# A change to a kernel

A Trainium2 kernel in raw Bass. Each change is traced through the code before it is run; then its result is given, and at the end why.

## The inputs

From the reference program:

~~~python
D_MODEL = 2048
BATCH = 1
SEQ = 256
DEPTH = 1
DEC_BATCH = 8
DEC_SEQ = 16
PAST_LEN = 256
CHUNK = 64
N_META = 16
H_ATT = 4
DQK_ATT = 128
DV_ATT = 256
H_M = 4
DQK_M = 128
DV_M = 256
D_FF = 4 * D_MODEL
N_BUCKETS = 32
MAX_DISTANCE = 128
Q_BLOCK = 128
M_BLOCK = 64
EPS = 1e-6
NEG = -1e30
ATT_QK = H_ATT * 2 * DQK_ATT
ATT_V = H_ATT * DV_ATT
M_QK = H_M * DQK_M
M_V = H_M * DV_M
N_IN = 2 * ATT_QK + ATT_V + 2 * M_QK + M_V + 2 * H_M + M_V
kernel_name = 'hymba_diffattn_mlstm_stream_step'
_drawn_inputs = setup_inputs
def setup_inputs(seed: int = 0) -> dict:
    key = jax.random.key(seed)
    ks = jax.random.split(key, 32)
    f32 = jnp.float32
    def nrm(k, shape, s):
        return s * jax.random.normal(k, shape, f32)
    return {
        'x_prompt': nrm(ks[0], (BATCH, SEQ, D_MODEL), 1.0),
        'x_sample': nrm(ks[1], (DEC_BATCH, DEC_SEQ, D_MODEL), 1.0),
        'cache_k': nrm(ks[2], (DEPTH, DEC_BATCH, PAST_LEN, H_ATT, 2 * DQK_ATT), 1.0),
        'cache_v': nrm(ks[3], (DEPTH, DEC_BATCH, PAST_LEN, H_ATT, DV_ATT), 1.0),
        'state_C': nrm(ks[4], (DEPTH, DEC_BATCH, H_M, DV_M, DQK_M), 1.0),
        'state_n': nrm(ks[5], (DEPTH, DEC_BATCH, H_M, DQK_M), 1.0),
        'state_m': nrm(ks[6], (DEPTH, DEC_BATCH, H_M), 1.0),
        'meta_tokens': nrm(ks[7], (N_META, D_MODEL), 1.0),
        'rel_bias': nrm(ks[8], (N_BUCKETS, H_ATT), 0.5),
        'norm1_g': 1.0 + nrm(ks[9], (DEPTH, D_MODEL), 0.02),
        'w_in': nrm(ks[10], (DEPTH, D_MODEL, N_IN), D_MODEL ** -0.5),
        'b_i': nrm(ks[11], (DEPTH, H_M), 0.1),
        'b_f': 3.0 + nrm(ks[12], (DEPTH, H_M), 0.1),
        'q_norm_g': 1.0 + nrm(ks[13], (DEPTH, DQK_ATT), 0.02),
        'k_norm_g': 1.0 + nrm(ks[14], (DEPTH, DQK_ATT), 0.02),
        'lambda_q1': nrm(ks[15], (DEPTH, DQK_ATT), 0.1),
        'lambda_k1': nrm(ks[16], (DEPTH, DQK_ATT), 0.1),
        'lambda_q2': nrm(ks[17], (DEPTH, DQK_ATT), 0.1),
        'lambda_k2': nrm(ks[18], (DEPTH, DQK_ATT), 0.1),
        'subln_g': 1.0 + nrm(ks[19], (DEPTH, DV_ATT), 0.02),
        'mnorm_g': 1.0 + nrm(ks[20], (DEPTH, M_V), 0.02),
        'w_out': nrm(ks[21], (DEPTH, D_MODEL, D_MODEL), D_MODEL ** -0.5),
        'norm2_g': 1.0 + nrm(ks[22], (DEPTH, D_MODEL), 0.02),
        'w_up': nrm(ks[23], (DEPTH, D_MODEL, D_FF), D_MODEL ** -0.5),
        'w_down': nrm(ks[24], (DEPTH, D_FF, D_MODEL), D_FF ** -0.5),
    }
def setup_inputs(seed=0):
    import zlib
    import numpy as np
    out = dict(_drawn_inputs(seed))
    spreads = {}
    factors = {'q_norm_g': 4.987, 'k_norm_g': 2.852, 'subln_g': 5.732, 'mnorm_g': 8.0, 'norm2_g': 3.436}
    for name, (base, spread) in spreads.items():
        noise = np.random.default_rng([zlib.crc32(name.encode()), seed]).standard_normal(out[name].shape)
        drawn = base * np.exp(spread * noise) if base else spread * noise
        out[name] = __import__('jax').numpy.asarray(drawn.astype(out[name].dtype))
    for name, factor in factors.items():
        out[name] = (out[name] * factor).astype(out[name].dtype)
    return out
~~~

## The kernel

This version passes the check below. Parts that the changes do not touch are left out, as marked.

~~~python
import math
from contextlib import ExitStack
import concourse.bass as bass
from concourse import mybir
P = 128
D = 2048
KT = D // P
SEQ, BD, TD, PAST, META = 256, 8, 16, 256, 16
CHUNK = 64
NH, DQ, DV = 4, 128, 256
DFF = 4 * D
NS = BD * TD
NPR = META + SEQ
TOK = NS + NPR
ROWS = (NS, P, P, NPR - 2 * P)
STARTS = (NPR, 0, P, 2 * P)
SAMPLE = slice(NPR, TOK)
LIVE = slice(META, TOK)
TAIL = ROWS[3]
# ... lines 20 to 24 left out
EPS = 1e-6
# ... lines 26 to 30 left out
ATT_SCALE = DQ ** -0.5
# ... lines 32 to 40 left out
T_OUT = 48
# ... lines 42 to 50 left out
    def add(self, key, bank):
        n = self.count.get(bank, 0)
        self.of[key] = (bank, n)
        self.count[bank] = n + 1
# ... lines 55 to 62 left out
    nk = keys_of(step)
    return [(at, min(P, nk - at)) for at in range(0, nk, P)]
# ... lines 65 to 73 stand in the diff
    return sorted(steps, key=lambda s: s[0])
def gate_plan():
    plan = [(n, "gate", n) for n in range(18)]
# ... lines 77 to 79 left out
def att_plan():
    plan = [(j // 2, "av", j) for j in range(8)] + [(2 * j + 1, "ko", j) for j in range(8)]
# ... lines 82 to 94 left out
def head_plan():
    last = 4 * (T_OUT - T_HEADS - 1)
    plan = [(FIRST_HEAD - 1, "enter", 0), (last + 1, "att_mix", 0), (last + 2, "att_mix", 1)]
# ... lines 98 to 104 stand in the diff
Y_STARTS = (NPR, META, META + P)
class Side:
# ... lines 107 to 116 left out
def plan_banks():
# ... lines 118 to 122 left out
    for _, what, n in GATE_PLAN:
# ... lines 124 to 130 left out
    for _, what, n in ATT_PLAN:
# ... lines 132 to 146 left out
    for _, what, h in HEAD_PLAN:
# ... lines 148 to 151 left out
        elif what == "scores":
            u.add(("sx", h), 3)
            u.add(("sy", h), 4)
        elif what == "states":
# ... lines 156 to 164 stand in the diff
            u.add(("cp", h), 0)
        elif what == "nout":
            u.add("nout", 1)
# ... lines 168 to 170 left out
def build(nc, x_prompt, x_sample, cache_k, cache_v, state_C, state_n, state_m, meta_tokens, rel_bias, norm1_g,
# ... lines 172 to 176 left out
    uses = plan_banks()
    with ctx:
        def sb(name, shape, dt=F32, scope=None):
            return (scope or ctx).enter_context(nc.sbuf_tensor(name, shape, dt))
        def sem(name):
            return ctx.enter_context(nc.semaphore(name))
# ... lines 183 to 185 left out
        gate_rows = nc.dram_tensor("gate_rows", [3, NH, TOK], F32).ap()
# ... lines 187 to 194 left out
        m1 = sb("m1", [P, 8, TOK])
        stage = sb("stage", [P, 4, TOK])
        with ExitStack() as s:
            gz = sb("gz", [P, 4 * NH * DV], scope=s)
# ... lines 199 to 205 stand in the diff
        ident = sb("ident", [P, P])
        ones = sb("ones", [P, P])
# ... lines 208 to 217 left out
        g_sub = sb("g_sub", [P, 2])
        g_m = sb("g_m", [P, NH * 2])
# ... lines 220 to 225 stand in the diff
        nlam = sb("nlam", [P, 1])
        st4 = sb("st4", [P, 6, 4])
# ... lines 228 to 238 left out
        with ExitStack() as s:
# ... lines 240 to 247 left out
            bias_p = sb("bias_p", [P, NH, sum(QKEYS)], scope=s)
            smx = sb("smx", [P, 4, 2], scope=s)
            ko = sb("ko", [P, 4, P], scope=s)
# ... lines 251 to 266 stand in the diff
            n_in = sb("n_in", [BD * NH, P], scope=s)
            nT = sb("nT", [P, BD, NH], scope=s)
            n_new = sb("n_new", [P, 9, NH], scope=s)
            n_out = sb("n_out", [9 * NH, P], scope=s)
            gmask = sb("gmask", [P, 2, P], scope=s)
# ... lines 272 to 278 left out
        bank = [ctx.enter_context(nc.psum_tensor(f"bank{i}", [P, 512], F32)) for i in range(5)]
        raw_landed = [sem(f"raw_landed{i}") for i in range(4)]
        hi_ready, lo_ready, w_used = sem("hi_ready"), sem("lo_ready"), sem("w_used")
# ... lines 282 to 285 left out
        def S(name):
            if name not in names:
                names[name] = sem(name)
            return names[name]
        def fill(e, key):
            b, n = uses[key]
            if n:
                e.wait_ge(free[b], n)
            return bank[b]
        def filled(ins, key):
            ins.then_inc(full[uses[key][0]], 1)
        def take(e, key):
            b, n = uses[key]
            e.wait_ge(full[b], n + 1)
            return bank[b]
        def taken(ins, key):
            ins.then_inc(free[uses[key][0]], 1)
        def read_out(e, *keys):
            for key in keys:
                b, n = uses[key]
                e.wait_ge(free[b], n + 1)
        def done(e, *keys):
            for key in keys:
                b, n = uses[key]
                e.wait_ge(full[b], n + 1)
# ... lines 311 to 319 left out
        def split_hi(e, pair, j, after=None):
# ... lines 321 to 328 left out
        def split_lo(e, pair, j, after=None):
# ... lines 330 to 336 left out
        def mm_tile(e, pair, j, hi, lo, before=None, after=None, at=slice(0, TOK), more=0, half_from=None):
# ... lines 338 to 359 left out
        def tile_done(e, pair, j, quarters=4):
            e.wait_ge(w_used, 8 * pair + 4 * j + quarters)
        def norm_squares(e, m, srcs, buf=0, ahead=0):
            if not (isinstance(m, int) and m == 0):
                e.wait_ge(S("n_summed"), m - ahead)
            for i, src in enumerate(srcs):
                last = e.activation(n_sq[:, buf + i], src, ACT.Square)
            last.then_inc(S("n_squared"), 1)
        def norm_sum(e, m, parts, buf=0):
            e.wait_ge(S("n_squared"), m + 1)
            if not (isinstance(m, int) and m == 0):
                e.wait_ge(S("n_meaned"), m)
            for i in range(parts):
                last = e.matmul(ssb[:, 0:TOK], ones[:], n_sq[:, buf + i], start=(i == 0), stop=(i == parts - 1))
            last.then_inc(S("n_summed"), 1)
        def norm_mean(e, m, width):
            e.wait_ge(S("n_summed"), m + 1)
            e.tensor_scalar(n_mean[:], ssb[:, 0:TOK], 1.0 / width, EPS, ALU.mult, ALU.add).then_inc(S("n_meaned"), 1)
        def norm_root(e, m):
            e.wait_ge(S("n_meaned"), m + 1)
            if not (isinstance(m, int) and m == 0):
                e.wait_ge(S("n_done"), m)
            e.activation(n_t[:], n_mean[:], ACT.Ln).then_inc(S("n_logged"), 1)
            e.wait_ge(S("n_logged"), m + 1)
            e.activation(n_y[:], n_t[:], ACT.Exp, scale=-0.5).then_inc(S("n_rooted"), 1)
            e.wait_ge(S("n_rooted"), m + 1)
            e.activation(n_t[:], n_y[:], ACT.Square).then_inc(S("n_y2"), 1)
        def norm_newton(e, m, scale=1.0):
            e.wait_ge(S("n_y2"), m + 1)
            e.scalar_tensor_tensor(n_t[:], n_t[:], -0.5 * scale, n_mean[:], ALU.mult, ALU.mult).then_inc(S("n_nwt"), 1)
            e.wait_ge(S("n_nwt"), 2 * m + 1)
            e.scalar_tensor_tensor(n_y[:], n_t[:], 1.5 * scale, n_y[:], ALU.add, ALU.mult).then_inc(S("n_nwt"), 1)
            e.wait_ge(S("n_nwt"), 2 * m + 2)
        def norm_apply(e, m, pairs):
# ... lines 394 to 400 stand in the diff
                return e.dma_start(out, in_).then_inc(S(name), 16)
            e.memset(ident[:], 0.0).then_inc(S("consts"), 1)
            e.memset(ones[:], 1.0).then_inc(S("consts"), 1)
# ... lines 404 to 434 left out
            for h in range(NH):
# ... lines 436 to 438 left out
                for i in range(2):
                    dma(bias_p[:, h, i * QKEYS[0]:i * QKEYS[0] + QKEYS[i]],
                        bass.AP(tensor=bias_rows.tensor, offset=at - META - P * i,
                                ap=[[SPAN - 1, P], [1, QKEYS[i]]]), "bias_in")
            dma(amask[:], attn_mask.rearrange("i p k -> p i k"), "bias_in")
# ... lines 444 to 451 stand in the diff
                dma(m_sample[0].rearrange("b h -> h b"), m_out[:, 0:BD], "m_stored")
                dma(m_prompt[0].rearrange("o h -> h o"), m_out[:, BD:BD + 1], "m_stored")
            read_out(e, *[("av", j) for j in range(8)])
# ... lines 455 to 458 left out
            for b in range(1, BD):
                done(e, ("kT", b - 1, 3))
                dma(kc[:], cache_k[0, b].rearrange("(a p) h n -> p a (h n)", p=P), "kc_in")
                if b >= 2:
                    done(e, ("o", b - 2))
                    dma(vc[:, b % 2], cache_v[0, b].rearrange("(a p) h n -> p a (h n)", p=P), f"vc_in{b % 2}")
            e.wait_ge(S("w_made"), len(STEPS))
# ... lines 466 to 472 stand in the diff
                dma(mvo[:, h % 2, 2 * x:2 * x + 2], mv_mo[8 * x + 2 * h:8 * x + 2 * h + 2].rearrange("a p t -> p a t"),
# ... lines 474 to 481 left out
            dma(cB[:], bass.AP(tensor=gate_rows.tensor, offset=0, ap=[[0, P], [TOK, NH], [1, TOK]]), "ml_in")
# ... lines 483 to 489 stand in the diff
            for h in range(NH):
                read_out(e, ("cn", h, 3))
# ... lines 492 to 505 left out
            e.wait_ge(S("n_done"), M_X2)
            for half in range(2):
                e.memset(n_y[:, half * TOK // 2:(half + 1) * TOK // 2], 0.0).then_inc(S("sq_added"), 1)
            with e.Fori(0, KT // 2) as i:
                for j in range(2):
                    e.wait_ge(S("x2_squared"), 2 * i + j + 1)
                    e.wait_ge(S("sq_added"), 2 * i + j + 2)
                    e.tensor_tensor(n_y[:, LIVE], n_y[:, LIVE], n_sq[:, j, LIVE], ALU.add).then_inc(S("sq_added"), 1)
# ... lines 514 to 593 left out
        def _(e):
# ... lines 595 to 659 left out
            def att_work():
                yield 0
                norm_root(e, M_AT - 1)
                for slot, what, n in ATT_PLAN:
# ... lines 664 to 687 left out
                    elif what == "exp":
                        nk = keys_of(step)
                        e.wait_ge(S("neg_max"), n + 1)
                        for c in range(2):
                            last = e.activation(s_sb[:, c, 0:nk], s_sb[:, c, 0:nk], ACT.Exp, bias=smx[:, 1, c:c + 1],
                                                accum_out=smx[:, 2, c:c + 1])
                        last.then_inc(S("p_made"), 1)
                    elif what == "turn":
# ... lines 696 to 700 left out
                        ins = e.activation(wT[:, n % 2, 0:len(wide)].rearrange("p a q -> p (a q)"),
                                           w[:, 0:len(wide) * P], ACT.Copy)
                        if len(wide) < len(parts):
                            x = len(wide)
                            ins = e.activation(wT[0:TAIL, n % 2, x], w[0:TAIL, x * P:(x + 1) * P], ACT.Copy)
                        taken(ins, ("w", step))
                    elif what == "out":
                        o = take(e, ("o", step))
                        if n < BD:
                            at = NPR + n * TD
                            ins = e.activation(zt[:, 0:8, at:at + TD],
                                               o[:, 3 * P:4 * P].rearrange("p (c q) -> p c q", q=TD), ACT.Copy)
                        else:
                            _, h, i = step
                            at = META + i * P
                            ins = e.activation(zt[:, 2 * h:2 * h + 2, at:at + P],
# ... lines 717 to 727 left out
            def head_work():
                for slot, what, h in HEAD_PLAN:
                    yield slot
                    vo = mvo[:, h % 2]
                    if what == "rows":
                        for half in range(2):
# ... lines 734 to 736 left out
                            e.activation(v_rows[:, 0:3, half * P:half * P + P],
                                         b[:, 0:3 * P].rearrange("p (r n) -> p r n", n=P), ACT.Copy)
                            ins = e.activation(v_rows[0:TAIL, 3, half * P:half * P + P], b[0:TAIL, 3 * P:4 * P],
                                               ACT.Copy)
# ... lines 741 to 758 stand in the diff
                        e.wait_ge(S(f"mo_in{h % 2}"), 16 * (h // 2 + 1))
                        e.activation(og_abs[:], vo[:, 2:4], ACT.Abs).then_inc(S("og_step"), 1)
                        e.wait_ge(S("og_step"), 3 * h + 1)
# ... lines 762 to 782 stand in the diff
            for t in range(T_HEADS, T_OUT2):
                split_hi(e, (t + 1) // 2, (t + 1) % 2, after=lambda q: side())
# ... lines 785 to 788 left out
            e.wait_ge(S("n_summed"), M_X2)
            with e.Fori(T_OUT2 // 2, T_MLP // 2) as p:
                for j in range(2):
                    def new_x(q):
                        if q % 2:
                            o = 4 * p + (2 * j + q // 2 - 2 * T_OUT2)
                            at = bass.ds(o, 1)
                            e.wait_ge(acc_free, 4 * p + (2 * j + q // 2 - T_OUT + 1))
                            e.wait_ge(S("sq_added"), o + 1)
                            e.activation(n_sq[:, q // 2:q // 2 + 1, LIVE], x2[:, at, LIVE],
                                         ACT.Square).then_inc(S("x2_squared"), 1)
                            e.activation(x2g_hi[:, at, LIVE], x2[:, at, LIVE], ACT.Copy,
                                         scale=g2[:, at]).then_inc(S("x2_hi_made"), 1)
# ... lines 802 to 809 left out
            def mlp_group(g, last):
                e.wait_ge(w_used, 4 * PER_GROUP * g + 4 * T_MLP)
                with e.Fori(0, KT // 2) as i:
                    for j in range(2):
                        split_hi(e, g * KT + i + (T_MLP // 2 + j), 1 - j)
                        e.wait_ge(S("u_made"), KT * g + 2 * i + j + 1)
                        e.activation(a_hi[:, bass.ds(2 * i + j, 1), LIVE], n_sq[:, j:j + 1, LIVE],
                                     ACT.Copy).then_inc(S("u_hi_made"), 1)
# ... lines 818 to 833 left out
        def _(e):
            tt, ts, stt = e.tensor_tensor, e.tensor_scalar, e.scalar_tensor_tensor
# ... lines 836 to 868 left out
            def scaled(p, j, out, scale=None):
                tile_done(e, p, j)
                a, r = (x.rearrange("p (o t) -> p o t", o=1) for x in (acc[j][:, 0:TOK], rstd_x[:]))
                if scale is None:
                    ins = tt(out, a, r, ALU.mult)
                else:
                    ins = stt(out, a, scale, r, ALU.mult, ALU.mult)
# ... lines 876 to 887 left out
            def gate(n):
# ... lines 889 to 895 left out
                elif n == 3:
                    e.wait_ge(S("f_moved"), 16)
                    step(ts(fpre[0:NH], fpre[0:NH], gate_b[:, 1:2], None, ALU.add))
                    stt(lf[0:NH], fpre[0:NH], -1.0, fpre[0:NH], ALU.mult, ALU.max).then_inc(S("f_abs"), 1)
# ... lines 900 to 919 left out
                elif n == 12:
# ... lines 921 to 923 left out
                    e.tensor_copy(m_out[:, 0:BD], per(mrow)[:, :, TD - 1]).then_inc(S("m_out_made"), 1)
                    e.tensor_copy(m_out[:, BD:BD + 1], mrow[0:NH, NPR - 1:NPR]).then_inc(S("m_out_made"), 1)
                elif n == 17:
# ... lines 927 to 932 stand in the diff
                    taken(e.tensor_copy(cols16[0:TAIL, 7], psum16[0:TAIL, 7]), "gcols")
            def gate_work():
                for slot, what, n in GATE_PLAN:
# ... lines 936 to 938 left out
                    elif what == "lam":
                        tt(lamp[:, 0:1], lamv[:, 0:1], lamv[:, 1:2], ALU.mult)
                        tt(lamp[:, 1:2], lamv[:, 2:3], lamv[:, 3:4], ALU.mult).then_inc(S("lam_prod"), 1)
# ... lines 942 to 962 left out
            e.tensor_copy(g_qk[:, 0:8], g_q[:].to_broadcast([P, 8])).then_inc(S("g_spread"), 1)
            e.tensor_copy(g_qk[:, 8:16], g_k[:].to_broadcast([P, 8])).then_inc(S("g_spread"), 1)
# ... lines 965 to 992 left out
            def link(ins):
                links[0] += 1
                ins.then_inc(chain, 1)
                e.wait_ge(chain, links[0])
            def scores(n, b):
# ... lines 998 to 1004 left out
                for c in range(2):
                    s_ = take(e, ("s", b, c))
                    ins = e.tensor_tensor_reduce(s_sb[:, c, 0:nk], s_[:, 0:nk], bias, ATT_SCALE, -3.0e38,
# ... lines 1008 to 1010 left out
                ts(smx[:, 1], smx[:, 0], -1.0, None, ALU.mult).then_inc(S("neg_max"), 1)
            def weights(n, b):
# ... lines 1013 to 1020 left out
                ins = stt(ws, s_sb[:, 1, 0:nk], smx[:, 3, 1:2], ws, ALU.mult, ALU.add)
                if n < BD:
# ... lines 1023 to 1025 left out
                    e.tensor_copy(w_new[:, n % 2, b * TD:(b + 1) * TD], w_sb[:, n % 2, PAST:KEYS]).then_inc(S("w_made"), 1)
                else:
# ... lines 1028 to 1034 stand in the diff
                    yield slot
                    if slot >= 1 and not normed:
# ... lines 1037 to 1075 left out
            def tile_out(t, q):
# ... lines 1077 to 1084 left out
                elif t >= T_OUT and q % 2:
# ... lines 1086 to 1088 left out
                    tt(x2[:, o, LIVE], acc[half][:, LIVE], stage[:, (o + 2) % 4, LIVE], ALU.add).then_inc(acc_free, 1)
# ... lines 1090 to 1096 left out
            stream(T_M, T_HEADS, side)
            def decay(h):
# ... lines 1099 to 1123 stand in the diff
                for r in range(2):
# ... lines 1125 to 1142 stand in the diff
                    half, b0 = i // 2, 4 * (i % 2)
                    for s_ in range(b0, b0 + 4):
                        ins = stt(C_rows[:, s_, half], C_rows[:, s_, half],
# ... lines 1146 to 1151 left out
                e.tensor_copy(C_pout[:].rearrange("p a d -> p (a d)"), b[:, 0:DV]).then_inc(S("Cp_made"), 1)
                tt(n_new[:, 0:BD, h], nT[:, :, h], iwB[:, h, TD - 1::TD], ALU.mult).then_inc(S("n_decayed"), 1)
                e.wait_ge(S("n_decayed"), h + 1)
                tt(n_new[:, 0:BD, h], n_new[:, 0:BD, h], b[:, DV:DV + BD], ALU.add)
                taken(e.tensor_copy(n_new[:, BD, h:h + 1], b[:, DV + BD:DV + BD + 1]), ("cp", h))
            def enter():
# ... lines 1158 to 1163 stand in the diff
                e.wait_ge(S("swm_made"), 1)
                read_out(e, "nT")
            def head_work():
                for slot, what, h in HEAD_PLAN:
                    yield slot
                    vo = mvo[:, h % 2]
# ... lines 1170 to 1176 left out
                    elif what == "rows":
# ... lines 1178 to 1181 left out
                        taken(e.tensor_copy(k_rows[0:TAIL, 3], b[0:TAIL, 3 * P:4 * P]), ("kn", h))
                    elif what == "decay":
# ... lines 1184 to 1205 stand in the diff
                            tt(a_lo[:, k, LIVE], vo[:, x, LIVE], a_hi[:, k, LIVE].bitcast(F32),
                               ALU.subtract).then_inc(S("mix_lo_made"), 1)
                    elif what == "nout":
                        b = take(e, "nout")
                        taken(e.tensor_copy(n_out[:], b[0:9 * NH, 0:P]), "nout")
# ... lines 1211 to 1213 left out
            with e.Fori(T_OUT2 // 2, T_MLP // 2) as p:
                for j in range(2):
                    def add_out(q):
                        if q % 2:
# ... lines 1218 to 1225 left out
                            stt(flat(x2g_lo), flat(x2), g2[:, at], flat(x2g_hi).bitcast(F32),
                                ALU.mult, ALU.subtract).then_inc(S("x2_lo_made"), 1)
# ... lines 1228 to 1272 left out
        def _(e):
            def mm(out, lhsT, rhs, start, stop):
                return e.matmul(out, lhsT, rhs, start=start, stop=stop, skip_group_check=True)
            def turn(key, blocks):
                b = fill(e, key)
                for at, src in blocks:
                    k, m = src.shape[0], src.shape[1]
                    last = e.transpose(b[0:m, at:at + k], src, ident[0:k, 0:k])
                filled(last, key)
# ... lines 1282 to 1302 left out
            def gate_work():
                for slot, what, n in GATE_PLAN:
# ... lines 1305 to 1309 left out
                    elif what == "rb":
                        e.wait_ge(S("rb_b_made"), 1)
                        for part, (lo, hi_) in enumerate(((0, 512), (512, SPAN))):
                            b = fill(e, ("rb", n, part))
                            filled(mm(b[:, 0:hi_ - lo], rb_b[:, n], oh[:, lo:hi_], True, True), ("rb", n, part))
# ... lines 1315 to 1320 stand in the diff
                                                   row[0:NH, STARTS[r]:STARTS[r] + ROWS[r]], ident[0:NH, 0:NH])
                        filled(last, "gcols")
# ... lines 1323 to 1338 left out
            def scores(n, b):
                if n < BD:
                    read_out(e, *[("kT", b, i) for i in range(4)])
                for c in range(2):
                    s_ = fill(e, ("s", b, c))
                    if n < BD:
                        q0 = NPR + b * TD
                        for h in range(NH):
                            hc = 2 * h + c
# ... lines 1348 to 1351 left out
                    else:
                        _, h, i = b
                        hc, q0 = 2 * h + c, META + i * P
# ... lines 1355 to 1383 left out
            def att_work():
                yield 0
                e.wait_ge(acc_free, T_M)
                for slot, what, n in ATT_PLAN:
# ... lines 1388 to 1390 left out
                    elif what == "ko":
                        e.wait_ge(S("n_done"), M_QK + 8 + n + 1)
# ... lines 1393 to 1399 left out
                    elif what == "scores":
                        e.wait_ge(S("n_done"), M_AT)
# ... lines 1402 to 1414 left out
            for t in range(T_M, T_HEADS):
                mm_tile(e, t // 2, t % 2, a_hi, a_lo, after=lambda q: side())
# ... lines 1417 to 1440 stand in the diff
                    b = fill(e, ("cn", h, i))
                    half, b0 = i // 2, 4 * (i % 2)
# ... lines 1443 to 1455 left out
            def head_work():
                for slot, what, h in HEAD_PLAN:
# ... lines 1458 to 1475 left out
                    elif what == "states":
                        e.wait_ge(S("C_in"), 32 * (h + 1))
                        for i in range(4):
                            turn(("ct", h, i), [(x * P, C_rows[:, (4 * i + x) // 2, x % 2]) for x in range(4)])
                    elif what == "num":
# ... lines 1481 to 1488 stand in the diff
                        filled(e.transpose(b[0:9 * NH, 0:P], n_new[:].rearrange("p b h -> p (b h)"), ident[:]), "nout")
# ... lines 1490 to 1501 left out
            e.wait_ge(S("n_meaned"), M_X2)
            mm(ssb[:, 0:TOK], ones[:], n_y[:], True, True).then_inc(S("n_summed"), 1)
# ... lines 1504 to 1560 left out
def kernel(**inputs):
# ... lines 1562 to 1569 left out
    for name, a in given.items():
        arrays[f"in_{name}"] = a
        args.append(nc.dram_tensor(f"in_{name}", a.shape, mybir.dt.from_np(a.dtype), kind="ExternalInput").ap())
    for i, shape in enumerate(OUTS):
        args.append(nc.dram_tensor(f"out_{i}", shape, F32, kind="ExternalOutput").ap())
# ... lines 1575 to 1577 left out
~~~

## The check

Each version is built for the chip and then run in the instruction-level simulator with its race detector on. The run must end, and the outputs must be finite and agree with the reference within bounds. A version can fail by a data race, a semaphore race, a deadlock, NaN or inf, wrong values, a read of memory that it has not written, or a refusal by the build. The simulator fills memory that was never written with NaN and refuses most reads of bytes that still belong to an earlier tile. The race detector takes semaphore waits and drains, with what follows from them, as order. Queue order serves between TensorE's matmuls and transposes, except in the row-tile case below; on another engine it does not order a compute instruction's write after an earlier compute instruction's read, whatever the distance. It also counts as data races, when nothing orders them, two engines on one PSUM bank and 32-partition quadrant, reads included; two matmuls from different row tiles of one tiling mode into one bank and quadrant; and two Pool instructions in which different Q7 cores both read or both write the same 16 partitions, the cores being counted from each operand's start partition. A wait on an engine's compute instruction covers its earlier compute instructions. Most reads of SBUF or PSUM bytes last written under another tensor's name are refused, padding included.

## Change 1, to the kernel above

~~~diff
--- before.py
+++ after.py
@@ -65,9 +65,11 @@
 FIRST_STREAM, PER_STREAM, KEYS_AT, STREAM_AT = 12, 5, (-4, -1), (0, 0, 0, 3, 4)
 FIRST_TILE, PER_TILE, TILE_AT = 49, 3, (1, 2, 4, 6, 7)
 NORM_AT = (0, 1, 1, 3)
-HEAD_STEPS = ("rows", "scores", "decay", "states", "weigh", "num", "divide", "new", "og", "square", "sum", "root",
-              "mix")
-HEAD_AT = (0, 1, 1, 4, 4, 5, 5, 8, 8, 8, 8, 8, 8)
+HEAD_STEPS = ("rows", "scores", "decay", "states", "weigh", "num", "hsum", "og", "hroot", "hturn", "mix", "new")
+HEAD_AT = (0, 1, 1, 4, 4, 5, 5, 6, 6, 7, 7, 8)
+NEW_AT = HEAD_AT[-1]
+EXPO_LATE, EXPO_TAIL = 3 * P, 5 * P
+DVX = DV + 2
 PER_HEAD = 10
 FIRST_HEAD = -2
 def in_order(steps):
@@ -98,7 +100,7 @@
     for h in range(NH):
         for at, what in zip(HEAD_AT, HEAD_STEPS):
             plan.append((FIRST_HEAD + PER_HEAD * h + at, what, h))
-    plan.append((FIRST_HEAD + PER_HEAD * (NH - 1) + HEAD_AT[7] + 1, "nout", 0))
+    plan.append((FIRST_HEAD + PER_HEAD * (NH - 1) + NEW_AT + 1, "nout", 0))
     return in_order(plan)
 GATE_PLAN, ATT_PLAN, HEAD_PLAN = gate_plan(), att_plan(), head_plan()
 Y_PLAN = [(4 * 4 * (c + 1) + 1 + r, r, c) for c in range(4) for r in range(3)]
@@ -156,9 +158,11 @@
             for i in range(4):
                 u.add(("ct", h, i), i % 3)
         elif what == "num":
-            u.add(("num0", h), 3)
-            u.add(("num1", h), 4)
-            u.add(("den", h), 0)
+            for x in range(3):
+                u.add(("num", x, h), (3, 4, 0)[x])
+        elif what == "hturn":
+            for x in range(2):
+                u.add(("hT", x, h), (3, 4)[x])
         elif what == "new":
             for i in range(4):
                 u.add(("cn", h, i), (1, 2, 1, 2)[i])
@@ -199,7 +203,7 @@
         with ExitStack() as s:
             av_rows = sb("av_rows", [P, 4, NH * DV], scope=s)
         C_rows = sb("C_rows", [P, BD, 2, P])
-        C_T = sb("C_T", [P, BD * 2, P])
+        C_T = sb("C_T", [P, BD, DVX])
         gate8, fpre, ipre, lf, bcum, mrow, arow, crow, emrow, swrow = (
             gz[:, n * TOK:(n + 1) * TOK] for n in range(10))
         iwrow = gate8
@@ -220,6 +224,8 @@
         m0 = sb("m0", [NH, BD])
         m_out = sb("m_out", [NH, BD + 1])
         cols = sb("cols", [P, 2, 4, NH])
+        emcol = sb("emcol", [P, 3, NH])
+        hc = sb("hc", [P, 9, 3])
         lamv = sb("lamv", [P, 4])
         lamp = sb("lamp", [P, 2])
         lame = sb("lame", [P, 2])
@@ -251,16 +257,15 @@
             amask = s_sb
         with ExitStack() as s:
             cB = sb("cB", [P, NH, TOK], scope=s)
-            emB = sb("emB", [P, NH, TOK], scope=s)
             iwB = sb("iwB", [P, NH, NS], scope=s)
             mvo = sb("mvo", [P, 2, 4, TOK], scope=s)
             og_abs = sb("og_abs", [P, 2, TOK], scope=s)
             k_rows = sb("k_rows", [P, 4, P], scope=s)
-            v_rows = sb("v_rows", [P, 4, DV], scope=s)
+            v_rows = sb("v_rows", [P, 4, DVX], scope=s)
+            h_rows = sb("h_rows", [P, 3, DV], scope=s)
             k_sw = sb("k_sw", [P, BD, P], scope=s)
-            expo = sb("expo", [P, NS + NPR + P + TAIL + TAIL], scope=s)
-            q_iw = sb("q_iw", [P, NS], scope=s)
-            q_n = sb("q_n", [P, NS], scope=s)
+            expo = sb("expo", [P, 6 * P], scope=s)
+            q_iw = sb("q_iw", [P, BD // 2, 2, 2 * TD], scope=s)
             swm = sb("swm", [P, NH, BD], scope=s)
             k_swp = sb("k_swp", [P, 3, P], scope=s)
             C_pout = sb("C_pout", [P, 2, P], scope=s)
@@ -394,7 +399,7 @@
             for out, src, g in pairs:
                 last = e.scalar_tensor_tensor(out, src, g, n_y[:], ALU.mult, ALU.mult)
             last.then_inc(S("n_done"), 1)
-        M_QK, M_AT, M_ML, M_X2 = 0, 16, 16 + NH, 16 + 2 * NH
+        M_QK, M_AT, M_X2 = 0, 16, 16 + NH
         @block.gpsimd
         def _(e):
             def dma(out, in_, name):
@@ -444,8 +449,7 @@
             for b in range(2):
                 dma(vc[:, b], cache_v[0, b].rearrange("(a p) h n -> p a (h n)", p=P), f"vc_in{b}")
             e.wait_ge(S("rows_exp"), 3)
-            for n, row in enumerate((crow, emrow)):
-                dma(gate_rows[n], row[0:NH], "rows_out")
+            dma(gate_rows[0], crow[0:NH], "rows_out")
             dma(gate_rows[2, :, 0:NS], iwrow[0:NH, 0:NS], "rows_out")
             e.wait_ge(S("m_out_made"), 2)
             with nc.allow_non_contiguous_dma("small"):
@@ -466,7 +470,7 @@
             e.wait_ge(S("ko_out"), 48 * 8)
             read_out(e, *[("o", a) for a in STEPS[-2:]])
             e.wait_ge(S("v_stored"), 48)
-            e.wait_ge(S("rows_out"), 48)
+            e.wait_ge(S("rows_out"), 32)
             def load_vo(h, x):
                 for i in range(2):
                     e.wait_ge(S(f"spilled{i}"), 16 * (4 * x + h + 1))
@@ -483,7 +487,6 @@
             dma(iwB[:], bass.AP(tensor=gate_rows.tensor, offset=2 * NH * TOK, ap=[[0, P], [TOK, NH], [1, NS]]),
                 "ml_in")
             load_C(0)
-            dma(emB[:], bass.AP(tensor=gate_rows.tensor, offset=NH * TOK, ap=[[0, P], [TOK, NH], [1, TOK]]), "em_in")
             load_vo(0, 1)
             load_vo(1, 0)
             load_vo(1, 1)
@@ -741,18 +744,27 @@
                             taken(ins, (f"vn{half}", h))
                     elif what == "decay":
                         e.wait_ge(S("expo_pre"), h + 1)
-                        for lo, hi_, r, n in ((0, 128, 0, P), (128, 400, 1, P), (400, 544, 2, P), (544, 560, 3, TAIL)):
+                        for lo, hi_, r, n in ((0, P, 0, P), (P, EXPO_LATE, 1, P),
+                                              (EXPO_LATE + P - META, EXPO_TAIL, 2, P),
+                                              (EXPO_TAIL + P - TAIL, EXPO_TAIL + P, 3, TAIL)):
                             last = e.activation(expo[0:n, lo:hi_], expo[0:n, lo:hi_], ACT.Exp,
                                                 bias=cols[0:n, 0, r, h:h + 1])
                         last.then_inc(S("expo_exp"), 1)
                     elif what == "states":
                         for i in range(4):
                             b = take(e, ("ct", h, i))
-                            ins = e.activation(C_T[:, 4 * i:4 * i + 4].rearrange("p a d -> p (a d)"), b[:], ACT.Copy)
+                            ins = e.activation(C_T[:, 2 * i:2 * i + 2, 0:DV], b[:].rearrange("p (s d) -> p s d", d=DV),
+                                               ACT.Copy)
                             taken(ins, ("ct", h, i))
-                    elif what == "num":
-                        b = take(e, ("den", h))
-                        taken(e.activation(cB[:, h], b[:, 0:TOK], ACT.Abs), ("den", h))
+                    elif what == "hsum":
+                        if h:
+                            done(e, ("hT", 1, h - 1))
+                            e.wait_ge(S("h_scaled"), h)
+                        e.wait_ge(S("h_step"), 9 * h + 2)
+                        for x in range(3):
+                            b = take(e, ("num", x, h))
+                            last = e.activation(h_rows[:, x], b[:, 0:DV], ACT.Square, accum_out=hc[:, 0, x:x + 1])
+                        last.then_inc(S("h_squared"), 1)
                     elif what == "og":
                         if h:
                             e.wait_ge(S("og_log"), h)
@@ -762,21 +774,27 @@
                         e.activation(og_abs[:], og_abs[:], ACT.Exp, scale=-1.0).then_inc(S("og_step"), 1)
                         e.wait_ge(S("og_step"), 3 * h + 2)
                         e.activation(og_abs[:], og_abs[:], ACT.Ln, bias=1.0).then_inc(S("og_step"), 1)
-                    elif what == "square":
-                        read_out(e, ("num0", h), ("num1", h))
-                        norm_squares(e, M_ML + h, [vo[:, 0], vo[:, 1]])
-                    elif what == "root":
-                        norm_root(e, M_ML + h)
+                    elif what == "hroot":
+                        e.wait_ge(S("h_meaned"), h + 1)
+                        e.activation(hc[:, 5], hc[:, 4], ACT.Ln).then_inc(S("h_logged"), 1)
+                        e.wait_ge(S("h_logged"), h + 1)
+                        e.activation(hc[:, 6], hc[:, 5], ACT.Exp, scale=-0.5).then_inc(S("h_rooted"), 1)
                         e.wait_ge(S("og_log"), h + 1)
                         e.activation(vo[:, 2:4], vo[:, 2:4], ACT.Exp).then_inc(S("og_made"), 1)
+                        e.wait_ge(S("h_scaled"), h + 1)
+                        for x in range(3):
+                            b = take(e, ("num", x, h))
+                            taken(e.activation(h_rows[:, x], b[:, 0:DV], ACT.Copy, scale=hc[:, 8, x:x + 1]),
+                                  ("num", x, h))
                     elif what == "mix":
-                        e.wait_ge(S("gated"), h + 1)
+                        read_out(e, ("hT", 0, h), ("hT", 1, h))
+                        e.wait_ge(w_used, 4 * (T_OUT - 1) + 3 + h // 2)
                         for x in range(2):
                             e.activation(a_hi[:, 8 + 2 * h + x, LIVE], vo[:, x, LIVE],
                                          ACT.Copy).then_inc(S("mix_hi_made"), 1)
                     elif what == "att_mix":
                         e.wait_ge(w_used, 4 * (T_OUT - 1) + h + 1)
-                        e.wait_ge(S("n_done"), M_ML)
+                        e.wait_ge(S("n_done"), M_X2)
                         for k in range(4 * h, 4 * h + 4):
                             e.activation(a_hi[:, k, LIVE], zt[:, k, LIVE], ACT.Copy).then_inc(S("mix_hi_made"), 1)
             side = Side(head_work())
@@ -927,6 +945,7 @@
                     b = take(e, "gcols")
                     cols16 = cols[:].rearrange("p a r h -> p (a r) h")
                     psum16 = b[:, 0:32].rearrange("p (a h) -> p a h", h=NH)
+                    e.tensor_copy(emcol[:], b[:, 32:32 + 3 * NH].rearrange("p (x h) -> p x h", h=NH))
                     e.tensor_copy(cols16[:, 0:3], psum16[:, 0:3])
                     e.tensor_copy(cols16[:, 4:7], psum16[:, 4:7])
                     e.tensor_copy(cols16[0:TAIL, 3], psum16[0:TAIL, 3])
@@ -1028,7 +1047,7 @@
                     ins.then_inc(S("w_made"), 1)
             def att_work():
                 yield 0
-                e.wait_ge(S("rows_out"), 48)
+                e.wait_ge(S("rows_out"), 32)
                 read_out(e, "gcols")
                 normed = False
                 for slot, what, n in ATT_PLAN:
@@ -1099,25 +1118,28 @@
                 if h:
                     done(e, ("cp", h - 1))
                 c = cB[:, h]
-                tt(expo[:, 0:128], c[:, SAMPLE], gmask[:, 1], ALU.add)
-                tt(expo[:, 128:256], c[:, 0:128], gmask[:, 0], ALU.add)
-                e.tensor_copy(expo[:, 256:400], c[:, 128:272])
-                tt(expo[:, 400:528], c[:, 128:256], gmask[:, 0], ALU.add)
-                e.tensor_copy(expo[:, 528:544], c[:, 256:272])
-                tt(expo[0:TAIL, 544:560], c[0:TAIL, 256:272], gmask[0:TAIL, 0, 0:TAIL],
+                e.tensor_copy(C_T[:, :, DV:DVX], nT[:, :, h:h + 1].to_broadcast([P, BD, DVX - DV]))
+                tt(expo[:, 0:P], c[:, SAMPLE], gmask[:, 1], ALU.add)
+                tt(expo[:, P:2 * P - META], c[:, META:P], gmask[:, 0, META:P], ALU.add)
+                e.tensor_copy(expo[:, 2 * P - META:EXPO_LATE], c[:, P:NPR])
+                late = EXPO_LATE + P - META
+                tt(expo[:, late:late + P], c[:, P:2 * P], gmask[:, 0], ALU.add)
+                e.tensor_copy(expo[:, late + P:EXPO_TAIL], c[:, 2 * P:NPR])
+                tt(expo[0:TAIL, EXPO_TAIL + P - TAIL:], c[0:TAIL, 2 * P:NPR], gmask[0:TAIL, 0, 0:TAIL],
                    ALU.add).then_inc(S("expo_pre"), 1)
-                tt(q_iw[:], m1[:, h, SAMPLE], iwB[:, h], ALU.mult).then_inc(S("q_iw_made"), 1)
-                e.wait_ge(S("q_iw_made"), h + 1)
-                tt(q_n[:].rearrange("p (b t) -> p b t", t=TD), q_iw[:].rearrange("p (b t) -> p b t", t=TD),
-                   nT[:, :, h:h + 1].to_broadcast([P, BD, TD]), ALU.mult).then_inc(S("q_n_made"), 1)
+                for x in range(2):
+                    by_pair = lambda a: a.rearrange("p (j x t) -> p j x t", x=2, t=TD)[:, :, x]
+                    ins = tt(q_iw[:, :, x, x * TD:(x + 1) * TD], by_pair(m1[:, h, SAMPLE]), by_pair(iwB[:, h]), ALU.mult)
+                ins.then_inc(S("q_iw_made"), 1)
             def weigh(h):
                 sx = take(e, ("sx", h))
                 e.wait_ge(S("expo_exp"), h + 1)
                 tt(expo[:, 0:128], expo[:, 0:128], sx[:, 0:128], ALU.mult)
-                tt(expo[:, 400:544], expo[:, 400:544], sx[:, 128:272], ALU.mult)
-                taken(tt(expo[0:TAIL, 544:560], expo[0:TAIL, 544:560], sx[0:TAIL, 272:288], ALU.mult), ("sx", h))
+                late, tail = expo[:, EXPO_LATE + P - META:EXPO_TAIL], expo[0:TAIL, EXPO_TAIL + P - TAIL:]
+                tt(late, late, sx[:, 128:272], ALU.mult)
+                taken(tt(tail, tail, sx[0:TAIL, 272:288], ALU.mult), ("sx", h))
                 sy = take(e, ("sy", h))
-                taken(tt(expo[:, 128:400], expo[:, 128:400], sy[:, 0:NPR], ALU.mult), ("sy", h))
+                taken(tt(expo[:, P:EXPO_LATE], expo[:, P:EXPO_LATE], sy[:, META:NPR], ALU.mult), ("sy", h))
                 read_out(e, ("kn", h))
                 tt(k_sw[:], k_rows[:, 0:1].to_broadcast([P, BD, P]),
                    swm[:, h].rearrange("p (s o) -> p s o", o=1).to_broadcast([P, BD, P]), ALU.mult)
@@ -1125,18 +1147,33 @@
                     ts(k_swp[:, r], k_rows[:, r + 1], cols[:, 1, r + 1, h:h + 1], None, ALU.mult)
                 ts(k_swp[0:TAIL, 2], k_rows[0:TAIL, 3], cols[0:TAIL, 1, 3, h:h + 1], None,
                    ALU.mult).then_inc(S("k_sw_made"), 1)
-            def divide(h):
-                if h == 0:
-                    e.wait_ge(S("em_in"), 16)
-                read_out(e, ("den", h))
-                tt(cB[:, h], cB[:, h], emB[:, h], ALU.max).then_inc(S("den_made"), 1)
-                e.wait_ge(S("den_made"), 2 * h + 1)
-                e.reciprocal(cB[:, h], cB[:, h]).then_inc(S("den_made"), 1)
-                e.wait_ge(S("den_made"), 2 * h + 2)
-                done(e, ("vn1", h))
-                for half in range(2):
-                    b = take(e, (f"num{half}", h))
-                    taken(tt(mvo[:, h % 2, half], b[:, 0:TOK], cB[:, h], ALU.mult), (f"num{half}", h))
+            one_h = S("h_step")
+            def h_step(ins, h, n):
+                ins.then_inc(one_h, 1)
+                e.wait_ge(one_h, 9 * h + n)
+            def h_mean(h):
+                if h:
+                    read_out(e, *[("num", x, h - 1) for x in range(3)])
+                for x in range(3):
+                    b = take(e, ("num", x, h))
+                    ins = ts(hc[:, 1, x:x + 1], b[:, DV:DV + 1], -1.0, emcol[:, x, h:h + 1], ALU.mult, ALU.max)
+                h_step(ins, h, 1)
+                for x in range(3):
+                    d = hc[:, 1, x:x + 1]
+                    ins = tt(d, bank[uses["num", x, h][0]][:, DV:DV + 1], d, ALU.max)
+                h_step(ins, h, 2)
+                h_step(e.reciprocal(hc[:, 2], hc[:, 1]), h, 3)
+                h_step(tt(hc[:, 3], hc[:, 2], hc[:, 2], ALU.mult), h, 4)
+                e.wait_ge(S("h_squared"), h + 1)
+                h_step(tt(hc[:, 3], hc[:, 3], hc[:, 0], ALU.mult), h, 5)
+                ts(hc[:, 4], hc[:, 3], 1.0 / DV, EPS, ALU.mult, ALU.add).then_inc(S("h_meaned"), 1)
+            def h_newton(h):
+                e.wait_ge(S("h_rooted"), h + 1)
+                h_step(tt(hc[:, 7], hc[:, 6], hc[:, 6], ALU.mult), h, 6)
+                h_step(tt(hc[:, 7], hc[:, 7], hc[:, 4], ALU.mult), h, 7)
+                h_step(ts(hc[:, 7], hc[:, 7], -0.5, 1.5, ALU.mult, ALU.add), h, 8)
+                h_step(tt(hc[:, 7], hc[:, 7], hc[:, 6], ALU.mult), h, 9)
+                tt(hc[:, 8], hc[:, 7], hc[:, 2], ALU.mult).then_inc(S("h_scaled"), 1)
             def new_states(h):
                 for i in range(4):
                     b = take(e, ("cn", h, i))
@@ -1158,6 +1195,10 @@
                 e.wait_ge(S("ml_in"), 16 * 5)
                 b = take(e, "nT")
                 taken(e.tensor_copy(nT[:].rearrange("p b h -> p (b h)"), b[:, 0:BD * NH]), "nT")
+                e.memset(v_rows[:, :, DV:DVX], 1.0)
+                e.memset(q_iw[:], 0.0)
+                e.memset(expo[:, EXPO_LATE:EXPO_LATE + P - META], 0.0)
+                e.memset(expo[0:TAIL, EXPO_TAIL:EXPO_TAIL + P - TAIL], 0.0)
                 for h in range(NH):
                     last = ts(swm[:, h], bmask[:], cols[:, 1, 0, h:h + 1], None, ALU.mult)
                 last.then_inc(S("swm_made"), 1)
@@ -1184,22 +1225,22 @@
                         decay(h)
                     elif what == "weigh":
                         weigh(h)
-                    elif what == "divide":
-                        divide(h)
+                    elif what == "hsum":
+                        h_mean(h)
+                    elif what == "hroot":
+                        h_newton(h)
                     elif what == "new":
                         new_states(h)
                     elif what == "og":
                         e.wait_ge(S("og_step"), 3 * h + 3)
                         stt(vo[:, 2:4], vo[:, 2:4], 0.0, og_abs[:], ALU.min, ALU.subtract).then_inc(S("og_log"), 1)
-                    elif what == "sum":
-                        norm_mean(e, M_ML + h, DV)
                     elif what == "mix":
-                        norm_newton(e, M_ML + h)
-                        norm_apply(e, M_ML + h, [(vo[:, x], vo[:, x], g_m[:, 2 * h + x:2 * h + x + 1])
-                                                 for x in range(2)])
-                        e.wait_ge(S("n_done"), M_ML + h + 1)
                         e.wait_ge(S("og_made"), h + 1)
-                        tt(vo[:, 0:2], vo[:, 0:2], vo[:, 2:4], ALU.mult).then_inc(S("gated"), 1)
+                        for x in range(2):
+                            b = take(e, ("hT", x, h))
+                            ins = stt(vo[:, x, LIVE], b[:, LIVE], g_m[:, 2 * h + x:2 * h + x + 1], vo[:, 2 + x, LIVE],
+                                      ALU.mult, ALU.mult)
+                            taken(ins, ("hT", x, h))
                         for x in range(2):
                             k = 8 + 2 * h + x
                             e.wait_ge(S("mix_hi_made"), k + 1)
@@ -1315,6 +1356,8 @@
                     elif n == 17:
                         e.wait_ge(S("rows_exp"), 3)
                         b = fill(e, "gcols")
+                        for x, at in enumerate((NPR, META, META + P)):
+                            e.transpose(b[0:P, 32 + NH * x:32 + NH * (x + 1)], emrow[0:NH, at:at + P], ident[0:NH, 0:NH])
                         for a, row in enumerate((arow, swrow)):
                             for r in range(4):
                                 last = e.transpose(b[0:ROWS[r], 4 * (4 * a + r):4 * (4 * a + r) + NH],
@@ -1417,24 +1460,26 @@
             side.finish()
             def numerators(h):
                 read_out(e, ("vn0", h), ("vn1", h), ("sx", h), ("sy", h), *[("ct", h, i) for i in range(4)])
-                e.wait_ge(S("q_n_made"), h + 1)
-                for half in range(2):
-                    key = (f"num{half}", h)
-                    b = fill(e, key)
-                    v = lambda r, n: v_rows[0:n, r, half * P:(half + 1) * P]
-                    mm(b[:, SAMPLE], v(0, P), expo[:, 0:128], True, False)
-                    for s_ in range(BD):
-                        at = NPR + s_ * TD
-                        mm(b[:, at:at + TD], C_T[:, 2 * s_ + half], q_iw[:, s_ * TD:(s_ + 1) * TD], False, False)
-                    mm(b[:, 0:272], v(1, P), expo[:, 128:400], False, False)
-                    mm(b[:, 128:272], v(2, P), expo[:, 400:544], False, False)
-                    filled(mm(b[:, 256:272], v(3, TAIL), expo[0:TAIL, 544:560], False, True), key)
-                b = fill(e, ("den", h))
-                mm(b[:, SAMPLE], ones[:], expo[:, 0:128], True, False)
-                mm(b[:, SAMPLE], ones[:], q_n[:], False, False)
-                mm(b[:, 0:272], ones[:], expo[:, 128:400], False, False)
-                mm(b[:, 128:272], ones[:], expo[:, 400:544], False, False)
-                filled(mm(b[:, 256:272], ones[0:TAIL], expo[0:TAIL, 544:560], False, True), ("den", h))
+                e.wait_ge(S("q_iw_made"), h + 1)
+                s_cols, late, tail = expo[:, 0:P], EXPO_LATE, EXPO_TAIL
+                b = fill(e, ("num", 0, h))
+                mm(b[:, 0:DVX], s_cols, v_rows[:, 0], True, False)
+                for x in range(2):
+                    for j in range(4):
+                        ins = mm(b[32 * j:32 * j + 32, 0:DVX], q_iw[:, j, x], C_T[:, 2 * j + x], False, x == 1)
+                filled(ins, ("num", 0, h))
+                b = fill(e, ("num", 1, h))
+                mm(b[:, 0:DVX], expo[:, P:2 * P], v_rows[:, 1], True, False)
+                filled(mm(b[:, 0:DVX], expo[0:META, late:late + P], v_rows[0:META, 2], False, True), ("num", 1, h))
+                b = fill(e, ("num", 2, h))
+                mm(b[:, 0:DVX], expo[:, 2 * P:3 * P], v_rows[:, 1], True, False)
+                mm(b[:, 0:DVX], expo[:, late + P:late + 2 * P], v_rows[:, 2], False, False)
+                filled(mm(b[:, 0:DVX], expo[0:TAIL, tail:tail + P], v_rows[0:TAIL, 3], False, True), ("num", 2, h))
+            def turn_heads(h):
+                read_out(e, *[("num", x, h) for x in range(3)])
+                for x in range(2):
+                    turn(("hT", x, h), [(at, h_rows[:, r, x * P:(x + 1) * P])
+                                        for r, at in enumerate((NPR, META, META + P))])
             def new_states(h):
                 e.wait_ge(S("k_sw_made"), h + 1)
                 for i in range(4):
@@ -1481,8 +1526,8 @@
                         numerators(h)
                     elif what == "new":
                         new_states(h)
-                    elif what == "sum":
-                        norm_sum(e, M_ML + h, 2)
+                    elif what == "hturn":
+                        turn_heads(h)
                     elif what == "nout":
                         read_out(e, ("cp", NH - 1))
                         b = fill(e, "nout")
~~~

### Trace

1. Hunks in order.
 - Tables: steps hsum, hroot, hturn replace divide, square, sum, root. Slots are 0,1,1,4,4,5,5,6,6,7,7,8; nout is at NEW_AT+1.
 - Banks: num x=0..2 on 3,4,0; hT on 3,4.
 - Buffers: C_T [P,8,258]; new emcol, hc, h_rows; v_rows width 258; expo 768; q_iw [P,4,2,32]; emB and q_n gone.
 - M_X2 becomes 20. The emrow store goes, so rows_out is 32. The emB load goes.
 - ScalarE: new exp ranges, the ct copy, hsum, hroot, and a w_used wait in mix.
 - VectorE: emcol copy, decay, weigh, h_mean, h_newton, memsets in enter, a new mix.
 - TensorE: emrow transposes, numerators with tokens on partitions, turn_heads.

2. Space. Removed: emB 6400 bytes and q_n 512. Added: h_rows 3072, expo 832, q_iw 512, C_T 64, v_rows 32, emcol 48, hc 108. The sum of the declared sizes falls.

3. expo. EXPO_LATE=384, EXPO_TAIL=640, late=496. Key row 1 holds queries 16..271 at 128..383 (112+144). Key row 2 has zeros at 384..495, then 496..639. The tail has zeros at 640..751, then 752..767. The Exp ranges are (0,128), (128,384), (496,640), (752,768), so the zeros survive. weigh multiplies 144 columns by `sx[:, 128:272]`, 16 by `sx[0:TAIL, 272:288]`, and 256 by `sy[:, META:NPR]`. All widths match.

4. numerators. Bank 4 holds queries 16..143: keys 0..127 plus `expo[0:META, late:late + P]`, keys 128..143, which is every later key that causality admits. Bank 0 holds queries 144..271, from columns 256..383, 512..639 and 640..767. Every byte read is written: the zeros by the memsets in enter, the rest by decay.

5. Sample part. q_iw[:, j, x] is 32 columns, with sample 2j+x in half x and memset zeros in the other half. Output goes to partitions 32j..32j+31. The first matmul has start=True over 128 partitions and 258 columns, setting every bit. Do the later start=False calls clear anything? By the Trainium skill's PSUM page a matmul clears only with first_mm, so all eight accumulate. Partition starts 0/32/64/96 are legal column tiles, and K=128 throughout keeps one row tile.

6. The two extra columns. v_rows[..., 256:258] is 1.0 from enter, and C_T[..., 256:258] is nT for the head. Column 256 is therefore the row sum plus q·n, the old denominator. TensorE waits `S("q_iw_made"), h + 1`, issued after both writes on VectorE. Rewriting C_T and q_iw for the next head follows `done(e, ("cp", h - 1))`, after all numerators reads; the ScalarE C_T copy follows a take of ct, filled after them too.

7. emcol. Three transposes fill b[0:128, 32:44] for starts 272, 16, 144, after `S("rows_exp"), 3`. VectorE copies before `taken(..., "gcols")`; att_work's read_out of gcols orders later reads on the same engine. The remaining rows_out stores are crow and iwrow, 2×16=32, and both printed waits say 32.

8. Denominator: max(-d, em), then max(d, that), equals max(|d|, em). The second tt has one PSUM input, which is legal. Do ScalarE and VectorE meet in a bank? ScalarE waits h_step 9h+2, the completion of VectorE's last read of this head's `num` results in all three banks. VectorE leaves this head's `num` results alone afterwards; only ScalarE releases them. There are nine h_step increments per head, so 9h+n is exact for h=0 (1..9) and h=3 (28..36).

9. hc reuse. Each in-place step follows an h_step wait. For h≥1, h_mean waits the num release of h-1, which follows h_scaled and ScalarE's read of hc[:,8]. hc[:,0] is rewritten after `S("h_scaled"), h`. hc[:,4..6] are covered by the h_meaned, h_logged, h_rooted chain. h_rows is rewritten after `done(e, ("hT", 1, h - 1))`; its Square and Copy writes are separated by h_scaled.

10. Cycle check. ScalarE order: hsum, og, hroot, mix; VectorE order is the same. h_mean needs h_squared, whose ScalarE step needs only h_step 2. hroot on ScalarE needs h_meaned and og_log, both from earlier VectorE steps. h_newton needs h_rooted, issued before ScalarE waits h_scaled. turn_heads waits the num releases. Nothing closes a loop.

11. mix. hT places tokens at 272, 16, 144, filling 16..399, exactly LIVE. stt has one PSUM input and two SBUF ones. The removed `done(e, ("vn1", h))` protected the V rows of vo; the hT take comes later on TensorE, so it covers that. ScalarE's read_out of both hT covers its read of vo.

12. a_hi rows 8+2h lie in quarter 3 for h=0,1 and quarter 4 for h=2,3 of tile 47; `4 * (T_OUT - 1) + 3 + h // 2` gives 191 and 192. Could mix of head 0, now slot 5, precede the second att_mix? T_HEADS is left out. With T_HEADS=46, att_mix sits at 5 and 6, so ScalarE's increments run 4, 6, 10. VectorE waits 9 and 10 and continues once att_mix 1 runs; att_mix 1 needs w_used 190, already below the 191 met. All waits are met. TensorE's wait for these rows is left out; in that order a count of 8 would stand for other rows, though VectorE's release of head 0's cn and cp banks comes after att_mix 1. No printed line shows a race.

13. Norm counts. All four per-head norms vanish from every engine (squares, sum, mean, root, newton, apply), so M_X2=16+4 is consistent; att_mix's former M_ML was also 20. Reuse of n_y after n_done 20 follows the last apply.

14. First writes in the scope: enter's memsets follow ml_in 80, which gpsimd issues after the last o reads. WAW on q_iw within VectorE is covered by `e.wait_ge(S("swm_made"), 1)`.

15. Weighing: no fault found. The riskiest new access is ScalarE's early write of a_hi, closed by the w_used wait; the residual risk is the hidden consumer of the mix counts. The forecast is that it should pass.

Verdict before the run: it passes the check (chance of passing: 77 in 100).

### Result

The version passed the check. It also gave the right result on a Trainium2 chip.

## Why change 1 passed

A near version failed with a data race:

~~~text
PsumBankConflict: PSUM bank conflict (core 0): Activation READ(bank3) and the earlier DVE READ(bank3) both use PSUM bank 6, partitions 0-31, and nothing orders them: the earlier instruction is DVE instruction #640 and engine Activation is only synchronized with DVE instructions through #633.
[cut]
~~~

From that version to this one:

~~~diff
--- before.py
+++ after.py
@@ -761,4 +761,5 @@
                             done(e, ("hT", 1, h - 1))
                             e.wait_ge(S("h_scaled"), h)
+                        e.wait_ge(S("h_step"), 9 * h + 2)
                         for x in range(3):
                             b = take(e, ("num", x, h))
@@ -788,4 +789,5 @@
                     elif what == "mix":
                         read_out(e, ("hT", 0, h), ("hT", 1, h))
+                        e.wait_ge(w_used, 4 * (T_OUT - 1) + 3 + h // 2)
                         for x in range(2):
                             e.activation(a_hi[:, 8 + 2 * h + x, LIVE], vo[:, x, LIVE],
~~~

The easiest place to break was `hsum`. Both engines read the three `num` banks, 3, 4 and 0, after the same TensorE fill: VectorE reads column `b[:, DV:DV + 1]` in `h_mean`, and ScalarE squares `b[:, 0:DV]`. `take` orders each engine after TensorE's fill, not after the other engine's reads of it.

The rule is on the Trainium skill's PSUM page and in the checker's terms: two engines on one bank and quadrant collide, reads included, even at different columns.

ScalarE's `e.wait_ge(S("h_step"), 9 * h + 2)` keeps them apart. Count 9h+2 comes with the last `tt(d, ..., d, ALU.max)`, after which VectorE reads no more of this head's `num` results in these banks. Only ScalarE's later `Copy` releases them.

The near version lacks that wait. Its message names an Activation read and DVE read #640, both of `bank3`, with Activation synchronised only through #633. #640 is likely one of `h_mean`'s reads for `x=0`.

The second added line, the `w_used` wait in `mix`, guards `a_hi` rows 8 to 15 until tile 47's quarters 3 and 4 are consumed (191 and 192). The message says nothing of it; its removal alone is not run.

The trace in hindsight. Step 8 decided it: it asked whether ScalarE and VectorE meet in a bank and closed that with the `h_step` wait, the line whose absence the near run shows failing. Its counts hold: 1 to 9 for head 0, 28 to 36 for head 3.

Recounted: 6912 bytes removed against 4668 added; `late` is 496 in `decay` but 384 in `numerators`, and step 4's columns use 384; 191 and 192 in step 12.

Step 15 ranked the `a_hi` write as riskiest; the near run demonstrates the bank reads instead. Step 12 rested on a guessed `T_HEADS` and on TensorE's left-out wait; the pass settles that doubt for this build.

To carry over. When a change makes ScalarE and VectorE both read one matmul result in PSUM, check for a wait that separates their reads of that bank and quadrant, since waiting on the producing matmul does not.
